# One transformer layer: SwiGLU FFNs, dilated and gated linear attention, cross-attention

A Trainium2 kernel in Tile, and a series of changes to it. Each change is traced through the code, then its result is given.

The kernel runs a half-step FFN, a middle phase of attention, gated linear attention and cross-attention, and a second half-step FFN. Weight groups arrive through `load` as DMAs on `SY` into raw tiles chosen by a place number from `places`; ScalarE and VectorE split each into `wh` and `wl`, and TensorE sums three products of the parts in PSUM. `strassen` forms two 512-column blocks of two weight groups in seven products, holding four raw tiles together, and adds further groups with `wgroup` and `whole`. The framework derives semaphores and slot releases from tile accesses, while `in_turn` keeps loads, casts and subtractions each in code order. Transposes and other follow-up work wait in `pend` and are emitted by `tick` between groups of matmuls.

## The inputs

The reference program's inputs, by name, type and shape:

~~~text
x: float32 [1, 256, 2048]
mem: float32 [1, 256, 2048]
ffn1_norm: float32 [1, 2048]
ffn1_w_gate: float32 [1, 2048, 5632]
ffn1_w_up: float32 [1, 2048, 5632]
ffn1_w_down: float32 [1, 5632, 2048]
mix_norm: float32 [1, 2048]
w_in: float32 [1, 2048, 6160]
attn_q_norm: float32 [1, 128]
attn_k_norm: float32 [1, 128]
gla_w_gate2: float32 [1, 16, 512]
gla_b_gate2: float32 [1, 512]
gla_out_norm: float32 [1, 256]
w_out: float32 [1, 2048, 2048]
xattn_norm: float32 [1, 2048]
mem_norm: float32 [1, 2048]
xattn_w_q: float32 [1, 2048, 512]
xattn_w_k: float32 [1, 2048, 512]
xattn_w_v: float32 [1, 2048, 512]
xattn_q_norm: float32 [1, 128]
xattn_k_norm: float32 [1, 128]
xattn_w_o: float32 [1, 512, 2048]
ffn2_norm: float32 [1, 2048]
ffn2_w_gate: float32 [1, 2048, 5632]
ffn2_w_up: float32 [1, 2048, 5632]
ffn2_w_down: float32 [1, 5632, 2048]
~~~

## The kernel

This version passes the check below.

~~~python
from contextlib import ExitStack
import concourse.bass as bass
import concourse.tile as tile
from concourse import mybir
from concourse.masks import make_identity
from concourse._compat import with_exitstack
F32 = mybir.dt.float32
F32R = mybir.dt.float32r
U32 = mybir.dt.uint32
AF = mybir.ActivationFunctionType
ALU = mybir.AluOpType
AX = mybir.AxisListType
PSUM = bass.MemoryType.PSUM
P = 128
S = 256
TT = S // P
D = 2048
NC = D // 512
FF = 5632
NF = FF // 512
EPS = 1e-6
NEG = 1e30
HD = 128
CH = 64
WPRI = 200
WARM = 10
WB = 4
PR0 = 10
PR1 = 9
ATT = 4
XK = 7
MEML = 3
SCD = 1
SCI = 1
ROPE = 8
XPRI = 170
MEM0 = 2
MEMS = 3
UB = 44
SB = 6
WRAW = 3
FRAW = 3
FWB = 3
PARTS = ((0, 1, 2, 3), (4, 5, 6, 7), (8, 9, 10))
@with_exitstack
def layer_kernel(ctx: ExitStack, tc: tile.TileContext, A: dict, out: bass.AP):
    nc = tc.nc
    V, SC, G, PE, SY = nc.vector, nc.scalar, nc.gpsimd, nc.tensor, nc.sync
    con = ctx.enter_context(tc.tile_pool(name="con", bufs=1))
    wp = ctx.enter_context(tc.tile_pool(name="wp", bufs=1))
    sp = ctx.enter_context(tc.tile_pool(name="sp", bufs=SB))
    st = ctx.enter_context(tc.tile_pool(name="st", bufs=16))
    pa = ctx.enter_context(tc.tile_pool(name="pa", bufs=4, space=PSUM))
    pm = ctx.enter_context(tc.tile_pool(name="pm", bufs=4, space=PSUM))
    phase = {}
    places = list(range(WRAW))
    def open_phase(name, half_step):
        phase.update(half_step=half_step, pool=tc.alloc_tile_pool(name=name, bufs=1, reuse_waits="tile"))
        for tag in ("wh", "wl"):
            if half_step:
                FT(tag, FWB, [P, 4, 512], F32R, tag)
            else:
                FT(tag, WB, [P, 2, 512], F32R, tag)
        if half_step:
            for i in range(WRAW, WRAW + FRAW):
                FT(f"raw{i}", 1, [P, 4, 512], F32, "raw")
                places.append(i)
            FT("h", 8, [P, 4, S], F32, "h")
    def raw_tile(place, shape):
        pool = wp if place < WRAW else phase["pool"]
        return pool.tile(shape, F32, tag=f"raw{place}", name="raw", bufs=1)
    def close_phase():
        places[:] = [i for i in places if i < WRAW]
        phase["pool"].release()
    def U(shape, dt, name):
        return phase["pool"].tile(shape, dt, tag="u", name=name, bufs=UB)
    def FT(tag, bufs, shape, dt, name):
        return phase["pool"].tile(shape, dt, tag=tag, name=name, bufs=bufs)
    def W2(shape, name, dt=F32):
        return sp.tile(shape, dt, tag="w", name=name)
    def ST(n, name):
        return st.tile([P, n], F32, tag="st", name=name)
    def PM(shape, name):
        return pm.tile(shape, F32, tag="ps", name=name)
    pend = []
    def later(n, fn):
        pend.append([n, fn])
    def tick():
        due = []
        for e in pend:
            e[0] -= 1
            if e[0] <= 0:
                due.append(e)
        for e in due:
            pend.remove(e)
            e[1]()
    issued = {}
    def in_turn(key, ins):
        if key in issued:
            tc.add_manual_dep(ins.ins, issued[key], mybir.DependencyInfo(
                mybir.DependencyClass.NoSync, mybir.DependencyReason.DATA), reason="weights in turn")
        issued[key] = ins.ins.name
    gain = con.tile([P, 82], F32, name="gain")
    xload, wload = [], []
    open_phase("half1", True)
    with tc.high_priority(100000):
        SY.dma_start(gain, A["gains"])
        for i, (W, g) in enumerate((("gate", 0), ("up", 0), ("gate", 1))):
            raw = raw_tile(i, [P, 4, 512])
            wload.append(raw)
            step = 2 if i else 1
            if i != 1:
                xr = FT("h", 8, [P, 4, S], F32, "xr")
                xload.append(xr)
            for k in range(0, 4, step):
                if i != 1:
                    SY.dma_start(xr[:, k:k + step], A["xT"][g, :, k:k + step])
                SY.dma_start(raw[:, k:k + step], A[f"ffn1_w_{W}"][0, g, :, k:k + step])
    xs = [con.tile([P, TT, 512], F32, name=f"x{c}") for c in range(NC)]
    def load(W, c, g):
        place = places.pop(0)
        if wload:
            return wload.pop(0), place
        with tc.high_priority(WPRI):
            raw = raw_tile(place, list(W.shape[-3:]))
            in_turn("load", SY.dma_start(raw, W[c, g]))
        return raw, place
    def split(wh, wl, src):
        return SC.copy(wh, src), V.tensor_sub(wl, src, wh.bitcast(F32))
    def wsplit(wh, wl, src):
        for key, ins in zip(("cast", "sub"), split(wh, wl, src)):
            in_turn(key, ins)
    def wgroup(W, c, g, fine=None, step=None):
        raw, place = load(W, c, g)
        places.append(place)
        n = W.shape[-1]
        kn = W.shape[-2]
        whole = phase["half_step"]
        m = kn if whole else kn // 2
        for h in range(1 if whole else 2):
            with tc.high_priority(WPRI):
                wh, wl = (FT(x, FWB if whole else WB, [P, m, n], F32R, x) for x in ("wh", "wl"))
                for i in range(0, m, step or m):
                    d = slice(i, i + (step or m))
                    if fine:
                        fine(m * h + i)
                    wsplit(wh[:, d], wl[:, d], raw[:, m * h + d.start:m * h + d.stop])
            ks = [(kn * g + m * h + kk, wh[:, kk], wl[:, kk]) for kk in range(m)]
            for i in range(0, m, kn // 2):
                yield ks[i:i + kn // 2]
    def mm3(acc, lhs, half, first, last, ts=range(TT), seeded=False):
        for t in ts:
            for i, (k, wh, wl) in enumerate(half):
                lh, ll = lhs(k, t)
                PE.matmul(acc[t], lh, wh, start=first and i == 0, stop=False, skip_group_check=seeded)
                PE.matmul(acc[t], lh, wl, start=False, stop=False, skip_group_check=seeded)
                PE.matmul(acc[t], ll, wh, start=False, stop=last and i == len(half) - 1, skip_group_check=seeded)
    def whole(acc, lhs, group, last):
        for i, j in ((0, 0), (1, 0), (0, 1)):
            for t in range(TT):
                for n, w in enumerate(group):
                    PE.matmul(acc[t], lhs(w[0], t)[i], w[1 + j], start=False,
                              stop=last and j == 1 and n == len(group) - 1, skip_group_check=True)
            if i or j:
                tick()
    def new_sums():
        return tuple(FT(n, 1, [P, 2, 4, S], F32R, n) for n in ("sh", "sl"))
    def sums_of(ga, gb):
        t0, t1 = slice(0, P), slice(P, S)
        sums = new_sums()
        fa, fb = (FT("h", 8, [P, 4, S], F32, n) for n in ("fa", "fb"))
        for f, (h, l) in ((fa, ga), (fb, gb)):
            V.tensor_add(f, h.bitcast(F32), l.bitcast(F32))
        V.tensor_sub(fb[:, :, t1], fa[:, :, t1], fb[:, :, t1])
        V.tensor_sub(fa[:, :, t1], fa[:, :, t0], fa[:, :, t1])
        V.tensor_sub(fa[:, :, t0], fb[:, :, t1], fa[:, :, t0])
        V.tensor_add(fb[:, :, t0], fb[:, :, t0], fa[:, :, t0])
        for i, f in enumerate((fa, fb)):
            split(*(x[:, i] for x in sums), f)
        return sums
    def product(acc, lhs, w, start):
        wh, wl = w
        first = start
        for i, j, w in ((0, 0, wh), (1, 0, wh), (0, 1, wl)):
            for k in range(4):
                PE.matmul(acc, lhs(k)[i], w[:, k], start=first, stop=j == 1 and k == 3, skip_group_check=not start)
                first = False
        tick()
    def strassen(Wl, cl, Wr, cr, lhs, ab, sums, groups, mid=None, last=False):
        a, b = ab
        (ral, pal), (rar, par) = load(Wl, cl, a), load(Wr, cr, a)
        (rbr, pbr), (rbl, pbl) = load(Wr, cr, b), load(Wl, cl, b)
        places.extend((pbl, par, pbr))
        def parts(src):
            with tc.high_priority(WPRI):
                wh, wl = (FT(x, FWB, [P, 4, 512], F32R, x) for x in ("wh", "wl"))
                wsplit(wh, wl, src)
            return wh, wl
        def add(dst, x, y):
            with tc.high_priority(WPRI):
                V.tensor_add(dst, x, y)
        def accumulate(dst, x):
            with tc.high_priority(WPRI):
                G.dma_start(dst, x, accum_op=ALU.add)
        def of(g, t):
            return lambda k: lhs(4 * g + k, t)
        def s_(i):
            g, t = ((1, 1), (0, 0), (0, 1), (1, 0))[i]
            return lambda k: tuple(x[:, g, k, t * P:(t + 1) * P] for x in sums)
        x, y = PM([P, 512], "x"), PM([P, 512], "y")
        c0l, c0r, c1r = (pa.tile([P, 512], F32, tag="acc", name="acc") for _ in range(3))
        product(x, of(a, 0), parts(ral), True)
        with tc.high_priority(WPRI):
            SC.copy(c0l, x)
        add(ral, ral, rar)
        accumulate(rar, rbr)
        product(y, s_(0), parts(ral), True)
        with tc.high_priority(WPRI):
            ys = W2([P, 512], "ys")
            SC.copy(ys, y)
        add(ral, ral, rbr)
        product(x, s_(1), parts(ral), False)
        with tc.high_priority(WPRI):
            V.tensor_sub(c0r, ys, x)
        product(c0l, of(b, 0), parts(rbl), False)
        accumulate(ral, rbl)
        product(x, s_(2), parts(rar), False)
        with tc.high_priority(WPRI):
            V.tensor_sub(c1r, ys, x)
        product(c0r, s_(3), parts(rbr), False)
        if mid:
            mid()
        accs = ((c0l, x), (c0r, c1r))
        for i, g in enumerate(groups):
            end = i == len(groups) - 1
            for j, (acc, W, c) in enumerate(zip(accs, (Wl, Wr), (cl, cr))):
                if last and end and j:
                    both = [w for half in wgroup(W, c, g) for w in half]
                    for t in range(TT):
                        mm3(acc, lhs, both, False, True, (t,), seeded=True)
                    break
                both = [w for half in wgroup(W, c, g) for w in half]
                whole(acc, lhs, both, end)
                if i == j == 0:
                    places.append(pal)
                    product(x, of(b, 1), parts(ral), False)
        return accs
    def proj(W, c, lhs, groups):
        n = W.shape[-1]
        acc = [pa.tile([P, n], F32, tag="acc", name="acc") for _ in range(TT)]
        groups = list(groups)
        for i, g in enumerate(groups):
            for h, half in enumerate(wgroup(W, c, g)):
                mm3(acc, lhs, half, i == 0 and h == 0, i == len(groups) - 1 and h == 1)
                tick()
        return acc
    def plain_pair(Wl, cl, Wr, cr, lhs, groups, fine=None):
        accs = tuple(tuple(pa.tile([P, 512], F32, tag="acc", name="acc") for _ in range(TT)) for _ in range(2))
        for i, g in enumerate(groups):
            for acc, W, c in zip(accs, (Wl, Wr), (cl, cr)):
                own = fine if i == 0 and acc is accs[0] else None
                for h, half in enumerate(wgroup(W, c, g, own, 1 if own else 2)):
                    mm3(acc, lhs, half, i == 0 and h == 0, i == len(groups) - 1 and h == 1)
                    tick()
                if fine and acc is accs[0] and g < NC - 1:
                    fine(4 * g + 4)
        return accs
    def split_from_psum(hi, lo, ps):
        SC.copy(hi, ps)
        V.tensor_sub(lo, ps, hi.bitcast(F32))
    xT = {}
    def xtiles(c):
        hi = con.tile([P, 4, S], F32R, name=f"xTh{c}", tag=f"xTh{c}")
        lo = con.tile([P, 4, S], F32R, name=f"xTl{c}", tag=f"xTl{c}")
        xT[c] = (hi, lo)
        return hi, lo
    def packed_load(src, k0, n):
        xr = U([P, n, S], F32, "xr")
        SY.dma_start(xr, src[k0 // 4, :, k0 % 4:k0 % 4 + n])
        return xr
    def packed(xr, k0, n, hi, lo, g0):
        if n == 1:
            SC.activation(xr[:, 0], xr[:, 0], AF.Copy, scale=gain[:, g0 + k0:g0 + k0 + 1])
        else:
            G.tensor_tensor(xr, xr, gain[:, g0 + k0:g0 + k0 + n].unsqueeze(2).broadcast_to([P, n, S]), op=ALU.mult)
        SC.copy(hi, xr)
        V.tensor_sub(lo, xr, hi.bitcast(F32))
    def sumsq(c, src, ss):
        for t in range(TT):
            junk = W2([P, 512], "junk")
            SC.activation(junk, src[:, t], AF.Square, accum_out=ss[:, t, c:c + 1])
    def norm_chunk(c, src, g0, ss):
        sumsq(c, src, ss)
        def turn():
            hi, lo = xtiles(c)
            for t in range(TT):
                tp = PM([P, 4, P], "tp")
                for j in range(4):
                    PE.transpose(tp[:, j], src[:, t, j * P:(j + 1) * P], ident)
                xg = W2([P, 4, P], "xg")
                V.tensor_tensor(xg, tp, gain[:, g0 + 4 * c:g0 + 4 * c + 4].unsqueeze(2).broadcast_to([P, 4, P]),
                                op=ALU.mult)
                sl = slice(t * P, (t + 1) * P)
                SC.copy(hi[:, :, sl], xg)
                V.tensor_sub(lo[:, :, sl], xg, hi[:, :, sl].bitcast(F32))
        later(1 + 2 * (c % 2), turn)
    def lhs_x(k, t):
        hi, lo = xT[k // 4]
        sl = slice(t * P, (t + 1) * P)
        return hi[:, k % 4, sl], lo[:, k % 4, sl]
    def rpow(dst, src):
        G.tensor_tensor(dst, src, mhalf[:, :src.shape[1]], op=ALU.pow)
    def rstd_of(ss, name):
        tot = ST(TT, name + "t")
        V.tensor_reduce(tot, ss, axis=AX.X, op=ALU.add)
        ms = ST(TT, name + "m")
        V.tensor_scalar(ms, tot, 1.0 / D, EPS, op0=ALU.mult, op1=ALU.add)
        r = con.tile([P, TT], F32, name=name)
        rpow(r, ms)
        return r
    def new_ss(name):
        return con.tile([P, TT, NC], F32, name=name)
    def ffn(pre, r, after, fine=None, last=False):
        wg, wu, wd = (A[f"{pre}_w_{n}"] for n in ("gate", "up", "down"))
        hT = {}
        def turn(f, hs):
            hi, lo = (FT("h", 8, [P, 4, S], F32R, n) for n in ("hTh", "hTl"))
            for t in range(TT):
                tp = PM([P, 4, P], "tp")
                for j in range(4):
                    PE.transpose(tp[:, j], hs[t][:, j * P:(j + 1) * P], ident)
                sl = slice(t * P, (t + 1) * P)
                with tc.high_priority(WPRI):
                    split_from_psum(hi[:, :, sl], lo[:, :, sl], tp)
            hT[f] = (hi, lo)
        def lhs_h(k, t):
            sl = slice(t * P, (t + 1) * P)
            return tuple(p[:, k % 4, sl] for p in hT[k // 4])
        sums = kept = None
        for part in PARTS:
            end = part is PARTS[-1]
            hsums = []
            def sums_h():
                with tc.high_priority(WPRI):
                    hsums.append(sums_of(hT[part[0]], hT[part[1]]))
            def sums_back():
                with tc.high_priority(WPRI):
                    hsums.append(new_sums())
                    for x, d in zip(hsums[-1], kept):
                        G.dma_start(x.bitcast(F32), d)
            for f in part:
                plain = sums is None
                if plain:
                    gate, upv = plain_pair(wg, f, wu, f, lhs_x, range(NC), fine)
                    with tc.high_priority(120):
                        sums = sums_of(xT[2], xT[3])
                    if callable(r):
                        r = r()
                else:
                    gate, upv = strassen(wg, f, wu, f, lhs_x, (2, 3), sums, (0, 1),
                                         mid=sums_h if f == part[-1] else None)
                sg, hs = [], []
                with tc.high_priority(WPRI):
                    for t in range(TT):
                        s = W2([P, 512], "sg")
                        SC.activation(s, gate[t], AF.Silu, scale=r[:, t:t + 1])
                        sg.append(s)
                    for t in range(TT):
                        h = W2([P, 512], "h")
                        V.scalar_tensor_tensor(h, upv[t], r[:, t:t + 1], sg[t], op0=ALU.mult, op1=ALU.mult)
                        hs.append(h)
                later(2, lambda f=f, hs=hs: turn(f, hs))
                if plain:
                    kept = [tc.dram_tile([P, 2, 4, S], F32, name=f"{pre}_{n}") for n in ("sh", "sl")]
                    for x, d in zip(sums, kept):
                        G.dma_start(d, x.bitcast(F32))
            for c in range(0, NC, 2):
                accs = strassen(wd, c, wd, c + 1, lhs_h, part[:2], hsums[0], part[2:],
                                mid=sums_back if c and not end else None, last=last and end and c == NC - 2)
                for d, acc in zip((c, c + 1), accs):
                    for t in range(TT):
                        V.scalar_tensor_tensor(xs[d][:, t], acc[t], 0.5, xs[d][:, t], op0=ALU.mult, op1=ALU.add)
                    if end:
                        after(d)
            sums = hsums[-1]
    def head_scale(acc, r, r2, t, scale_in, sign, name):
        sq = W2([P, 4, HD], "sq")
        SC.activation(sq, acc.rearrange("p (h d) -> p h d", d=HD), AF.Square)
        ss = ST(4, name + "s")
        V.tensor_reduce(ss, sq, axis=AX.X, op=ALU.add)
        ms = ST(4, name + "m")
        a, b = (1.0, HD * EPS) if scale_in else (1.0 / HD, EPS)
        V.tensor_scalar(ms, ss, r2[:, t:t + 1], None, op0=ALU.mult)
        V.tensor_scalar(ms, ms, a, b, op0=ALU.mult, op1=ALU.add)
        rs = ST(4, name + "r")
        rpow(rs, ms)
        f = ST(4, name + "f")
        V.tensor_scalar(f, rs, r[:, t:t + 1], sign, op0=ALU.mult, op1=ALU.mult)
        return f
    def squared(r, name):
        r2 = con.tile([P, TT], F32, name=name)
        V.tensor_mul(r2, r, r)
        return r2
    mhalf = con.tile([P, P], F32, name="mhalf")
    V.memset(mhalf, -0.5)
    warm = ST(1, "warm")
    SC.activation(warm, mhalf[:, 0:1], AF.Silu)
    wps = PM([P, P], "wps")
    for i in range(WARM):
        PE.matmul(wps, mhalf, mhalf, start=True, stop=True)
    ident = con.tile([P, P], F32, name="ident")
    make_identity(nc, ident)
    def first(k):
        if k < 4:
            if k == 0:
                xtiles(0)
            hi, lo = xT[0]
            packed(xload[0][:, k:k + 1], k, 1, hi[:, k:k + 1], lo[:, k:k + 1], 0)
            if k == 3:
                xload.pop(0)
        else:
            with tc.high_priority(WPRI):
                hi, lo = xtiles(k // 4)
                if xload:
                    xr = xload.pop(0)
                else:
                    xr = FT("h", 8, [P, 4, S], F32, "xr")
                    SY.dma_start(xr, A["xT"][k // 4])
                if k > 4:
                    for c in (k // 2 - 4, k // 2 - 3):
                        SY.dma_start(xs[c], A["x"][0, :, c * 512:(c + 1) * 512].rearrange("(t p) d -> p t d", p=P))
                for j in (0, 2):
                    packed(xr[:, j:j + 2], k + j, 2, hi[:, j:j + 2], lo[:, j:j + 2], 0)
    def load_x():
        ss1 = new_ss("ss1")
        for c in range(NC):
            with tc.high_priority(XPRI - 34 * c):
                sumsq(c, xs[c], ss1)
        return rstd_of(ss1, "r1")
    ss2 = new_ss("ss2")
    ffn("ffn1", load_x, lambda c: norm_chunk(c, xs[c], 16, ss2), fine=first)
    r2 = rstd_of(ss2, "r2")
    close_phase()
    open_phase("middle", False)
    win = A["w_in"]
    r2sq = squared(r2, "r2sq")
    rq = con.tile([P, TT], F32, name="rq")
    V.tensor_scalar(rq, r2, float(HD) ** -0.5, None, op0=ALU.mult)
    graw = U([P, 16, 16], F32, "graw")
    SY.dma_start(graw, A["w_rank"])
    ghl = U([P, 16, 32], F32R, "ghl")
    SC.copy(ghl[:, :, 0:16], graw)
    V.tensor_sub(ghl[:, :, 16:32], graw, ghl[:, :, 0:16].bitcast(F32))
    wg2 = U([33, 512], F32, "wg2")
    SY.dma_start(wg2, A["w_rank2"])
    glrT = U([33, S], F32, "glrT")
    G.memset(glrT[32:33, :], 1.0)
    keep = U([P, P], F32, "keep")
    G.memset(keep, 1.0)
    G.memset(keep.rearrange("p (c j) -> p c j", j=CH)[:, :, 0:1], 0.0)
    hm = con.tile([P, 2], F32, name="hm")
    G.memset(hm, 0.0)
    G.memset(hm[0:CH, 0:1], 1.0)
    G.memset(hm[CH:P, 1:2], 1.0)
    cm = U([P, P], U32, "cm")
    SY.dma_start(cm, A["c_chunk"])
    gon = U([P, 256], F32, "gon")
    SY.dma_start(gon, A["gla_out_norm"][0].partition_broadcast(P))
    cnt = U([P, 384], F32, "cnt")
    SY.dma_start(cnt, A["c_count"])
    off = U([P, 384], F32, "off")
    SY.dma_start(off, A["c_mask"])
    def per_t(name):
        return [U([P, 4, P], F32, name) for _ in range(TT)]
    eb, enb, edec = per_t("eb"), per_t("enb"), per_t("edec")
    qeT, keT, kdT = per_t("qeT"), per_t("keT"), per_t("kdT")
    def gated(which, c):
        acc = proj(win, c, lhs_x, range(4))
        sc_ = []
        for t in range(TT):
            qs = U([P, 512], F32, "qs")
            SC.activation(qs, acc[t], AF.Copy, scale=(rq if which == "q" else r2)[:, t:t + 1])
            sc_.append(qs)
        def turn():
            for t in range(TT):
                tp = PM([P, 4, P], "tp")
                for j in range(4):
                    PE.transpose(tp[:, j], sc_[t][:, j * P:(j + 1) * P], ident)
                if which == "q":
                    V.tensor_mul(qeT[t], tp, eb[t])
                else:
                    V.tensor_mul(keT[t], tp, enb[t])
                    V.tensor_mul(kdT[t], tp, edec[t])
        return turn
    q_turn = gated("q", 6)
    r2b = con.tile([P, TT, 32], F32, name="r2b")
    V.tensor_copy(r2b, r2.unsqueeze(2).broadcast_to([P, TT, 32]))
    gps = PM([32, S], "gps")
    for k in range(16):
        hi, lo = xT[k // 4]
        PE.matmul(gps, ghl[:, k], hi[:, k % 4], start=(k == 0), stop=False)
        PE.matmul(gps, ghl[:, k], lo[:, k % 4], start=False, stop=(k == 15))
    rps = PM([32, S], "rps")
    for t in range(TT):
        PE.matmul(rps[:, t * P:(t + 1) * P], r2b[:, t], ident, start=True, stop=True)
    rrow = W2([32, S], "rrow")
    SC.copy(rrow, rps)
    V.tensor_mul(glrT[0:32, :], gps, rrow)
    def decays():
        zps, lzs = [], []
        for t in range(TT):
            zp = PM([P, 4, P], "zp")
            for h in range(4):
                PE.matmul(zp[:, h], wg2[:, h * P:(h + 1) * P], glrT[:, t * P:(t + 1) * P], start=True, stop=True)
            zps.append(zp)
        for t in range(TT):
            lz = U([P, 4, P], F32, "lz")
            SC.activation(lz, zps[t], AF.Abs)
            lzs.append(lz)
        for t in range(TT):
            SC.activation(lzs[t], lzs[t], AF.Exp, scale=-1.0)
        for t in range(TT):
            SC.activation(lzs[t], lzs[t], AF.Ln, bias=1.0)
        for t in range(TT):
            la = U([P, 4, P], F32, "la")
            V.scalar_tensor_tensor(la, zps[t], 0.0, lzs[t], op0=ALU.min, op1=ALU.subtract)
            cb = U([P, 4, P], F32, "cb")
            for h in range(4):
                V.tensor_tensor_scan(cb[:, h], keep, la[:, h], 0.0, op0=ALU.mult, op1=ALU.add)
            cb4 = cb.rearrange("p h (c j) -> p (h c) j", j=CH)
            bd = U([P, 8, CH], F32, "bd")
            V.tensor_tensor(bd, cb4[:, :, CH - 1:CH].broadcast_to([P, 8, CH]), cb4, op=ALU.subtract)
            SC.activation(eb[t], cb, AF.Exp, scale=1.0 / 16.0)
            SC.activation(enb[t], cb, AF.Exp, scale=-1.0 / 16.0)
            SC.activation(edec[t].rearrange("p h (c j) -> p (h c) j", j=CH), bd, AF.Exp, scale=1.0 / 16.0)
    later(1, decays)
    later(7, q_turn)
    k_turn = gated("k", 7)
    kd = []
    def kd_turn():
        for t in range(TT):
            tp = PM([P, 4, P], "tp")
            for j in range(4):
                PE.transpose(tp[:, j], kdT[t][:, j], ident)
            for c in range(2 if t == 0 else 1):
                k_ = U([P, 4, P], F32, "kd")
                SC.activation(k_, tp, AF.Copy, scale=hm[:, c:c + 1])
                kd.append(k_)
    at = per_t("at")
    for t in range(TT):
        G.memset(at[t], 0.0)
    def gated_scores():
        for t in range(TT):
            ap = PM([P, 4, P], "ap")
            for h in range(4):
                PE.matmul(ap[:, h], keT[t][:, h], qeT[t][:, h], start=True, stop=True)
            V.copy_predicated(at[t], cm.unsqueeze(1).broadcast_to([P, 4, P]), ap)
    later(1, k_turn)
    later(3, gated_scores)
    later(4, kd_turn)
    vg = [[U([P, 512], F32, "vg") for _ in range(TT)] for _ in range(2)]
    og = [[U([P, 512], F32, "og") for _ in range(TT)] for _ in range(2)]
    sts = {}
    orr = {}
    def states(p2):
        for c in range(3):
            t, j = c // 2, c % 2
            dsp = PM([P, 2, 256], "dsp")
            for hh in range(2):
                PE.matmul(dsp[:, hh], kd[c][:, 2 * p2 + hh], vg[p2][t][:, hh * 256:hh * 256 + 256], start=True, stop=True)
            sh = U([P, 2, 256], F32, "sh")
            if c == 0:
                SC.copy(sh, dsp)
            else:
                for hh in range(2):
                    V.scalar_tensor_tensor(sh[:, hh], sts[p2, c - 1][:, hh],
                                           eb[t][:, 2 * p2 + hh, j * CH + CH - 1:j * CH + CH], dsp[:, hh],
                                           op0=ALU.mult, op1=ALU.add)
            sts[p2, c] = sh
    def outputs(p2):
        oss = ST(4, "oss")
        for t in range(TT):
            op = PM([P, 2, 256], "op")
            for hh in range(2):
                h = 2 * p2 + hh
                PE.matmul(op[:, hh], at[t][:, h], vg[p2][t][:, hh * 256:hh * 256 + 256], start=True, stop=True)
                for c in (2 * t, 2 * t + 1):
                    if c:
                        rows = slice((c % 2) * CH, (c % 2) * CH + CH)
                        PE.matmul(op[rows, hh], qeT[t][:, h, rows], sts[p2, c - 1][:, hh], start=False,
                                  stop=False, skip_group_check=True)
            SC.copy(og[p2][t], op.rearrange("p a b -> p (a b)"))
            for hh in range(2):
                junk = W2([P, 256], "junk")
                SC.activation(junk, og[p2][t][:, hh * 256:hh * 256 + 256], AF.Square,
                              accum_out=oss[:, 2 * t + hh:2 * t + hh + 1])
        om = ST(4, "om")
        V.tensor_scalar(om, oss, 1.0 / 256, EPS, op0=ALU.mult, op1=ALU.add)
        rr = con.tile([P, 4], F32, name=f"orr{p2}")
        rpow(rr, om)
        orr[p2] = rr
    for p2 in range(2):
        acc = proj(win, 8 + p2, lhs_x, range(4))
        for t in range(TT):
            SC.activation(vg[p2][t], acc[t], AF.Copy, scale=r2[:, t:t + 1])
        later(1, lambda p2=p2: states(p2))
        later(3, lambda p2=p2: outputs(p2))
    mT = {}
    def gate_turn(p2, o2s):
        for t in range(TT):
            hi = U([P, 4, P], F32R, "mTh")
            lo = U([P, 4, P], F32R, "mTl")
            tp = PM([P, 4, P], "tp")
            for j in range(4):
                PE.transpose(tp[:, j], o2s[t][:, j * P:(j + 1) * P], ident)
            split_from_psum(hi, lo, tp)
            mT[2 + p2, t] = (hi, lo)
    for p2 in range(2):
        acc = proj(win, 10 + p2, lhs_x, range(4))
        o2s = []
        for t in range(TT):
            sr = W2([P, 2, 256], "sr")
            SC.activation(sr, acc[t].rearrange("p (a b) -> p a b", b=256), AF.Silu, scale=r2[:, t:t + 1])
            gs_ = W2([P, 2, 256], "gsr")
            G.tensor_tensor(gs_, sr, gon.unsqueeze(1).broadcast_to([P, 2, 256]), op=ALU.mult)
            o2 = U([P, 512], F32, "o2")
            for hh in range(2):
                vs = slice(hh * 256, hh * 256 + 256)
                V.scalar_tensor_tensor(o2[:, vs], og[p2][t][:, vs], orr[p2][:, 2 * t + hh:2 * t + hh + 1], gs_[:, hh],
                                       op0=ALU.mult, op1=ALU.mult)
            o2s.append(o2)
        later(2, lambda p2=p2, o2s=o2s: gate_turn(p2, o2s))
    gb = W2([P, 4, HD], "gb")
    SY.dma_start(gb.rearrange("p a d -> p (a d)"), A["rope_gains"].partition_broadcast(P))
    tab = per_t("tab")
    for t in range(TT):
        SY.dma_start(tab[t], A["c_rope"][t * P:(t + 1) * P])
        G.tensor_tensor(tab[t], tab[t], gb, op=ALU.mult)
    T = {}
    pn = {}
    def roped(which, g, i, c):
        acc = proj(win, c, lhs_x, range(4))
        qns = []
        for t in range(TT):
            f = head_scale(acc[t], r2, r2sq, t, which == "q", 1.0, which)
            un = W2([P, 4, 2, 64], "un")
            for h in range(4):
                SC.activation(un[:, h].rearrange("p s d -> p (s d)"), acc[t][:, h * HD:(h + 1) * HD], AF.Copy,
                              scale=f[:, h:h + 1])
            a_ = tab[t][:, 2 * i].unsqueeze(1).broadcast_to([P, 4, HD])
            t1 = W2([P, 4, HD], "t1")
            G.tensor_tensor(t1, un.rearrange("p h s d -> p h (s d)"), a_, op=ALU.mult)
            t2 = W2([P, 4, 2, 64], "t2")
            for s in range(2):
                b_ = tab[t][:, 2 * i + 1, 64 * s:64 * s + 64].unsqueeze(1).broadcast_to([P, 4, 64])
                V.tensor_tensor(t2[:, :, s], un[:, :, 1 - s], b_, op=ALU.mult)
            qn = U([P, 4, HD], F32, "qn")
            V.tensor_add(qn, t1, t2.rearrange("p h s d -> p h (s d)"))
            qns.append(qn)
        def turn():
            for h0 in (0, 2):
                tp = PM([P, 2, TT, P], "tp")
                for j in range(2):
                    for t in range(TT):
                        PE.transpose(tp[:, j, t], qns[t][:, h0 + j], ident)
                dst = U([P, 2, S], F32, which + "T")
                SC.copy(dst, tp.rearrange("p a t d -> p a (t d)"))
                T[which, g, h0] = dst
        later(ROPE, turn)
    def scores(g, h0):
        qT, kT = T["q", g, h0], T["k", g, h0]
        for j in range(2):
            h = h0 + j
            sc = PM([P, 384], "sc")
            PE.matmul(sc[:, 0:128], qT[:, j, 0:128], kT[:, j, 0:128], start=True, stop=True)
            PE.matmul(sc[:, 128:384], qT[:, j, 128:256], kT[:, j, :], start=True, stop=True)
            s_ = W2([P, 384], "s_")
            mn = ST(2, "mn")
            den = ST(2, "den")
            p_ = W2([P, 384], "p_")
            pc = U([P, 384], F32, "pc")
            for t, sl in ((0, slice(0, 128)), (1, slice(128, 384))):
                V.tensor_tensor_reduce(s_[:, sl], sc[:, sl], off[:, sl], 1.0, 3e38, ALU.add, ALU.min, mn[:, t:t + 1])
                SC.activation(p_[:, sl], s_[:, sl], AF.Exp, bias=mn[:, t:t + 1], scale=-1.0)
                V.scalar_tensor_tensor(pc[:, sl], p_[:, sl], 1.0, cnt[:, sl], op0=ALU.mult, op1=ALU.mult,
                                       accum_out=den[:, t:t + 1])
            rd = ST(2, "rd")
            V.reciprocal(rd, den)
            for t, sl in ((0, slice(0, 128)), (1, slice(128, 384))):
                SC.activation(pc[:, sl], pc[:, sl], AF.Copy, scale=rd[:, t:t + 1])
            pn[g, h] = pc
    def probs_turn(g):
        for h in range(4):
            tp = PM([P, 3, P], "tp")
            for j in range(3):
                PE.transpose(tp[:, j], pn[g, h][:, j * P:(j + 1) * P], ident)
            pT = U([P, 3, P], F32, "pT")
            SC.copy(pT, tp)
            pn[g, h] = pT
    def attend(g, va):
        for h0 in (0, 2):
            hi = U([P, 2, S], F32R, "mTh")
            lo = U([P, 2, S], F32R, "mTl")
            op = PM([P, 2, S], "op")
            for j in range(2):
                h = h0 + j
                hs = slice(h * HD, (h + 1) * HD)
                PE.matmul(op[:, j], va[0][:, hs], pn[g, h][:, 0:2].rearrange("p a b -> p (a b)"), start=True, stop=False)
                PE.matmul(op[:, j, 128:256], va[1][:, hs], pn[g, h][:, 2], start=False, stop=True)
            split_from_psum(hi, lo, op)
            mT[g, "h", h0] = (hi, lo)
    def values(g):
        acc = proj(win, 4 + g, lhs_x, range(4))
        va = []
        for t in range(TT):
            v_ = U([P, 512], F32, "va")
            SC.activation(v_, acc[t], AF.Copy, scale=r2[:, t:t + 1])
            va.append(v_)
        later(ATT, lambda: attend(g, va))
    def lhs_m(k, t):
        g = k // 4
        if g >= 2:
            return tuple(p[:, k % 4] for p in mT[g, t])
        return tuple(p[:, k % 2, t * P:(t + 1) * P] for p in mT[g, "h", k % 4 // 2 * 2])
    roped("q", 0, 0, 0)
    roped("k", 0, 1, 2)
    later(ROPE + SCD, lambda: scores(0, 0))
    later(ROPE + SCD + SCI, lambda: scores(0, 2))
    roped("q", 1, 0, 1)
    later(PR0, lambda: probs_turn(0))
    roped("k", 1, 1, 3)
    later(ROPE + SCD, lambda: scores(1, 0))
    later(ROPE + SCD + SCI, lambda: scores(1, 2))
    ssm = new_ss("ssm")
    mm = {}
    def mem_chunk(c):
        xrs = [packed_load(A["memT"], 4 * c + j, 2) for j in (0, 2)]
        def split():
            for j in (0, 2):
                hi = U([P, 2, S], F32R, "memh")
                lo = U([P, 2, S], F32R, "meml")
                packed(xrs[j // 2], 4 * c + j, 2, hi, lo, 48)
                mm[2 * c + j // 2] = (hi, lo)
        later(MEML, split)
    def mem_sq(c):
        for t in range(TT):
            mr = U([P, 512], F32, "mr")
            SY.dma_start(mr, A["mem"][0, t * P:(t + 1) * P, c * 512:(c + 1) * 512])
            junk = W2([P, 512], "junk")
            SC.activation(junk, mr, AF.Square, accum_out=ssm[:, t, c:c + 1])
    def lhs_mem(k, t):
        return tuple(p[:, k % 2, t * P:(t + 1) * P] for p in mm[k // 2])
    for c in range(NC):
        later(MEM0 + MEMS * c, lambda c=c: mem_chunk(c))
    values(0)
    later(PR1, lambda: probs_turn(1))
    values(1)
    for c in range(NC):
        later(1 + c, lambda c=c: mem_sq(c))
    def heads_T(acc, r, rsq, which, gcol, n):
        uns = []
        for t in range(TT):
            f = head_scale(acc[t], r, rsq, t, which == "q", -1.0 if which == "q" else 1.0, "x" + which)
            un = U([P, 4, HD], F32, "un")
            for h in range(4):
                SC.activation(un[:, h], acc[t][:, h * HD:(h + 1) * HD], AF.Copy, scale=f[:, h:h + 1])
            uns.append(un)
        def turn():
            for h0 in (0, 2):
                tp = PM([P, 2, TT, P], "tp")
                for j in range(2):
                    for t in range(TT):
                        PE.transpose(tp[:, j, t], uns[t][:, h0 + j], ident)
                dst = U([P, 2, S], F32, which + "T")
                SC.activation(dst, tp.rearrange("p a t d -> p a (t d)"), AF.Copy, scale=gain[:, gcol:gcol + 1])
                T["x" + which, h0] = dst
        later(n, turn)
    acc = proj(A["xattn_w_k"], 0, lhs_mem, range(4))
    rm = rstd_of(ssm, "rm")
    rmsq = squared(rm, "rmsq")
    heads_T(acc, rm, rmsq, "k", 81, XK)
    ss3 = new_ss("ss3")
    for c in range(NC):
        acc = proj(A["w_out"], c, lhs_m, (2, 3, 0, 1))
        for t in range(TT):
            V.tensor_add(xs[c][:, t], acc[t], xs[c][:, t])
        norm_chunk(c, xs[c], 32, ss3)
    r3 = rstd_of(ss3, "r3")
    r3sq = squared(r3, "r3sq")
    acc = proj(A["xattn_w_q"], 0, lhs_x, range(4))
    heads_T(acc, r3, r3sq, "q", 80, 3)
    xp = {}
    def xscores(h0):
        for h in (h0, h0 + 1):
            sc = PM([P, TT, S], "sc")
            for t in range(TT):
                PE.matmul(sc[:, t], T["xq", h0][:, h - h0, t * P:(t + 1) * P], T["xk", h0][:, h - h0], start=True, stop=True)
            mn = ST(2, "mn")
            V.tensor_reduce(mn, sc, axis=AX.X, op=ALU.min)
            den = ST(2, "den")
            p_ = U([P, TT, S], F32, "p_")
            for t in range(TT):
                SC.activation(p_[:, t], sc[:, t], AF.Exp, bias=mn[:, t:t + 1], scale=-1.0, accum_out=den[:, t:t + 1])
            rd = ST(2, "rd")
            V.reciprocal(rd, den)
            for t in range(TT):
                V.tensor_scalar(p_[:, t], p_[:, t], rd[:, t:t + 1], None, op0=ALU.mult)
            xp[h] = p_
    def xprobs_turn(h0):
        for h in (h0, h0 + 1):
            tp = PM([P, 2, TT, P], "tp")
            for t in range(TT):
                for j in range(2):
                    PE.transpose(tp[:, j, t], xp[h][:, t, j * P:(j + 1) * P], ident)
            pT = U([P, 2, S], F32, "pT")
            SC.copy(pT, tp.rearrange("p a b c -> p a (b c)"))
            xp[h] = pT
    later(4, lambda: xscores(0))
    later(5, lambda: xscores(2))
    later(6, lambda: xprobs_turn(0))
    later(7, lambda: xprobs_turn(2))
    ox = {}
    def xattend(h0, vm):
        hi = U([P, 2, S], F32R, "oh")
        lo = U([P, 2, S], F32R, "ol")
        op = PM([P, 2, S], "op")
        for a in range(2):
            for j in range(2):
                PE.matmul(op[:, a], vm[:, j, a * HD:(a + 1) * HD], xp[h0 + a][:, j], start=(j == 0), stop=(j == 1))
        split_from_psum(hi, lo, op)
        ox[h0 // 2] = (hi, lo)
    def lhs_o(k, t):
        return tuple(p[:, k % 2, t * P:(t + 1) * P] for p in ox[k // 2])
    for hv in range(2):
        acc = proj(A["xattn_w_v"], hv, lhs_mem, range(2))
        vm = U([P, TT, 256], F32, "vm")
        for t in range(TT):
            SC.activation(vm[:, t], acc[t], AF.Copy, scale=rm[:, t:t + 1])
        later(3 if hv == 0 else 1, lambda hv=hv, vm=vm: xattend(2 * hv, vm))
    ss4 = new_ss("ss4")
    wo = A["xattn_w_o"]
    for c in range(0, NC, 2):
        pair = (c, c + 1)
        acc = {d: [pa.tile([P, 512], F32, tag="acc", name="acc") for _ in range(TT)] for d in pair}
        gens = {d: wgroup(wo, d, 0) for d in pair}
        for h in range(2):
            for d in pair:
                mm3(acc[d], lhs_o, next(gens[d]), h == 0, h == 1)
                tick()
        for d in pair:
            for t in range(TT):
                V.tensor_add(xs[d][:, t], acc[d][t], xs[d][:, t])
            norm_chunk(d, xs[d], 64, ss4)
    r4 = rstd_of(ss4, "r4")
    close_phase()
    def store(c):
        for t in range(TT):
            SC.dma_start(out[0, t * P:(t + 1) * P, c * 512:(c + 1) * 512], xs[c][:, t])
    open_phase("half2", True)
    ffn("ffn2", r4, store, last=True)
    close_phase()
    assert not pend
def _pack(w, n=512):
    import numpy as np
    w = np.asarray(w)
    kn = 2048 // n
    K, N = w.shape
    return np.ascontiguousarray(w.reshape(K // (P * kn), kn, P, N // n, n).transpose(3, 0, 2, 1, 4))
def _columns(x):
    import numpy as np
    return np.ascontiguousarray(np.asarray(x).T.reshape(NC, 4, P, S).transpose(0, 2, 1, 3))
def _layouts(a):
    import numpy as np
    a = {k: np.asarray(v) for k, v in a.items()}
    r = {"x": a["x"], "mem": a["mem"], "xT": _columns(a["x"][0]), "memT": _columns(a["mem"][0])}
    for n in ("ffn1_w_gate", "ffn1_w_up", "ffn1_w_down", "w_out", "xattn_w_q", "xattn_w_k", "xattn_w_o",
              "ffn2_w_gate", "ffn2_w_up", "ffn2_w_down"):
        r[n] = _pack(a[n][0])
    r["xattn_w_v"] = _pack(a["xattn_w_v"][0], 256)
    r["w_in"] = _pack(a["w_in"][0][:, :6144])
    r["w_rank"] = np.ascontiguousarray(a["w_in"][0][:, 6144:].reshape(16, P, 16).transpose(1, 0, 2))
    r["w_rank2"] = np.concatenate([a["gla_w_gate2"][0], a["gla_w_gate2"][0], a["gla_b_gate2"]], axis=0)
    cols = [a[n][0].reshape(16, P).T for n in ("ffn1_norm", "mix_norm", "xattn_norm", "mem_norm", "ffn2_norm")]
    cols += [a[n].T for n in ("xattn_q_norm", "xattn_k_norm")]
    r["gains"] = np.ascontiguousarray(np.concatenate(cols, axis=1))
    r["gla_out_norm"] = a["gla_out_norm"]
    g = []
    for n in ("attn_q_norm", "attn_k_norm"):
        v = a[n][0]
        g += [v, v[64:], v[:64]]
    r["rope_gains"] = np.concatenate(g)
    return r
def _constants():
    import numpy as np
    half = HD // 2
    inv = np.float32(10000.0) ** (-np.arange(half, dtype=np.float32) / np.float32(half))
    ang = np.arange(S, dtype=np.float32)[:, None] * inv.astype(np.float32)[None, :]
    cos, sin = np.cos(ang), np.sin(ang)
    a, b = np.concatenate([cos, cos], 1), np.concatenate([-sin, sin], 1)
    rope = np.stack([-a, -b, a, b], axis=1).astype(np.float32)
    i, j = np.arange(S)[:, None], np.arange(S)[None, :]
    cnt = np.zeros((S, S), np.float32)
    for w, r in ((128, 1), (512, 4), (2048, 16)):
        cnt += (j <= i) & ((i - j) % r == 0) & ((i - j) // r <= w // r)
    cnt = np.concatenate([cnt[:P, :P], cnt[P:]], axis=1)
    mask = np.where(cnt > 0, 0.0, NEG).astype(np.float32)
    k, q = np.arange(P)[:, None], np.arange(P)[None, :]
    chunk = ((k <= q) & (k // CH == q // CH)).astype(np.uint32)
    return {"c_rope": rope, "c_count": cnt, "c_mask": mask, "c_chunk": chunk}
def kernel(**inputs):
    import numpy as _np
    import concourse.bacc as _bacc
    import concourse.tile as _tile
    from concourse import mybir as _mybir
    from concourse.bass_utils import run_bass_kernel_spmd as _run
    nc = _bacc.Bacc("TRN2", target_bir_lowering=False, num_devices=1)
    arrays, args = {}, {}
    for name, a in list(_layouts(inputs).items()) + list(_constants().items()):
        a = _np.ascontiguousarray(a)
        arrays[f"in_{name}_dram"] = a
        args[name] = nc.dram_tensor(f"in_{name}_dram", a.shape, _mybir.dt.from_np(a.dtype), kind="ExternalInput").ap()
    out = nc.dram_tensor("out_0_dram", (1, S, D), F32, kind="ExternalOutput").ap()
    with _tile.TileContext(nc) as tc:
        layer_kernel(tc, args, out)
    r = _run(nc, [arrays], core_ids=[0])
    return r.results[0]["out_0_dram"]
~~~

## The check

Each version is built for the chip and then run in the instruction-level simulator with its race detector on. The run must end, and the outputs must be finite and agree with the reference within bounds. A version can fail by a data race (a PSUM bank conflict among them), a semaphore race, a deadlock, NaN or inf, wrong values, a read of memory that it has not written, or a refusal by the build. The simulator fills memory that was never written with NaN and refuses most reads of bytes that still belong to an earlier tile. Tile gives a tile its slot at its first write; tiles of one tag take their slots in the order in which the code first writes them, while other ready work may be reordered; a deadlock over slots is found when the kernel is built.

## Change 1, to the kernel above

~~~diff
--- before.py
+++ after.py
@@ -47,30 +47,24 @@
     nc = tc.nc
     V, SC, G, PE, SY = nc.vector, nc.scalar, nc.gpsimd, nc.tensor, nc.sync
     con = ctx.enter_context(tc.tile_pool(name="con", bufs=1))
-    wp = ctx.enter_context(tc.tile_pool(name="wp", bufs=1))
+    wp = ctx.enter_context(tc.tile_pool(name="wp", bufs=3))
     sp = ctx.enter_context(tc.tile_pool(name="sp", bufs=SB))
     st = ctx.enter_context(tc.tile_pool(name="st", bufs=16))
     pa = ctx.enter_context(tc.tile_pool(name="pa", bufs=4, space=PSUM))
     pm = ctx.enter_context(tc.tile_pool(name="pm", bufs=4, space=PSUM))
     phase = {}
-    places = list(range(WRAW))
     def open_phase(name, half_step):
-        phase.update(half_step=half_step, pool=tc.alloc_tile_pool(name=name, bufs=1, reuse_waits="tile"))
+        phase.update(half_step=half_step, loads=0,
+                     pool=tc.alloc_tile_pool(name=name, bufs=1, reuse_waits="tile"))
         for tag in ("wh", "wl"):
             if half_step:
                 FT(tag, FWB, [P, 4, 512], F32R, tag)
             else:
                 FT(tag, WB, [P, 2, 512], F32R, tag)
         if half_step:
-            for i in range(WRAW, WRAW + FRAW):
-                FT(f"raw{i}", 1, [P, 4, 512], F32, "raw")
-                places.append(i)
+            FT("raw", FRAW, [P, 4, 512], F32, "raw")
             FT("h", 8, [P, 4, S], F32, "h")
-    def raw_tile(place, shape):
-        pool = wp if place < WRAW else phase["pool"]
-        return pool.tile(shape, F32, tag=f"raw{place}", name="raw", bufs=1)
     def close_phase():
-        places[:] = [i for i in places if i < WRAW]
         phase["pool"].release()
     def U(shape, dt, name):
         return phase["pool"].tile(shape, dt, tag="u", name=name, bufs=UB)
@@ -106,7 +100,7 @@
     with tc.high_priority(100000):
         SY.dma_start(gain, A["gains"])
         for i, (W, g) in enumerate((("gate", 0), ("up", 0), ("gate", 1))):
-            raw = raw_tile(i, [P, 4, 512])
+            raw = wp.tile([P, 4, 512], F32, tag="raw", name="raw")
             wload.append(raw)
             step = 2 if i else 1
             if i != 1:
@@ -118,21 +112,26 @@
                 SY.dma_start(raw[:, k:k + step], A[f"ffn1_w_{W}"][0, g, :, k:k + step])
     xs = [con.tile([P, TT, 512], F32, name=f"x{c}") for c in range(NC)]
     def load(W, c, g):
-        place = places.pop(0)
         if wload:
-            return wload.pop(0), place
+            phase["loads"] += 1
+            return wload.pop(0)
+        kn, n = W.shape[-2:]
         with tc.high_priority(WPRI):
-            raw = raw_tile(place, list(W.shape[-3:]))
+            nth = phase["loads"]
+            phase["loads"] += 1
+            if phase["half_step"] and nth % 6 >= 3:
+                raw = FT("raw", FRAW, [P, kn, n], F32, "raw")
+            else:
+                raw = wp.tile([P, kn, n], F32, tag="raw", name="raw")
             in_turn("load", SY.dma_start(raw, W[c, g]))
-        return raw, place
+        return raw
     def split(wh, wl, src):
         return SC.copy(wh, src), V.tensor_sub(wl, src, wh.bitcast(F32))
     def wsplit(wh, wl, src):
         for key, ins in zip(("cast", "sub"), split(wh, wl, src)):
             in_turn(key, ins)
     def wgroup(W, c, g, fine=None, step=None):
-        raw, place = load(W, c, g)
-        places.append(place)
+        raw = load(W, c, g)
         n = W.shape[-1]
         kn = W.shape[-2]
         whole = phase["half_step"]
@@ -188,9 +187,8 @@
         tick()
     def strassen(Wl, cl, Wr, cr, lhs, ab, sums, groups, mid=None, last=False):
         a, b = ab
-        (ral, pal), (rar, par) = load(Wl, cl, a), load(Wr, cr, a)
-        (rbr, pbr), (rbl, pbl) = load(Wr, cr, b), load(Wl, cl, b)
-        places.extend((pbl, par, pbr))
+        ral, rar = load(Wl, cl, a), load(Wr, cr, a)
+        rbr, rbl = load(Wr, cr, b), load(Wl, cl, b)
         def parts(src):
             with tc.high_priority(WPRI):
                 wh, wl = (FT(x, FWB, [P, 4, 512], F32R, x) for x in ("wh", "wl"))
@@ -242,7 +240,6 @@
                 both = [w for half in wgroup(W, c, g) for w in half]
                 whole(acc, lhs, both, end)
                 if i == j == 0:
-                    places.append(pal)
                     product(x, of(b, 1), parts(ral), False)
         return accs
     def proj(W, c, lhs, groups):
~~~

The change drops the `places` list and its one-slot tags, and lets `load` rotate through a three-slot `raw` tag in `wp` and another in the phase pool, chosen by `phase["loads"]`. Two things are to be checked: whether every `load` in `strassen` reuses a slot whose last reader, `parts(ral)` included, comes earlier in the code, and whether the preloaded `wload` tiles fit the count's rotation.

In `strassen` the four loads have counts n to n+3, and the first `wgroup` takes n+4 before `product(x, of(b, 1), parts(ral), False)` casts `ral` for the last time. `rar`, `rbr` and `rbl` are last read before `mid`, and in a half-step phase a `wgroup` tile is read by its `wsplit` before the first yield. Under `nth % 6 >= 3` three counts go to `wp` and three to the phase pool, with three slots each. No load before n+6 can need the slot of `ral`, and even n+5 stands after the last `parts(ral)`. Every slot wait points to earlier code.

The preload fills `wp` with gate 0, up 0, gate 1, the order in which `plain_pair` asks. Each pop adds one to `phase["loads"]`, so these are counts 0, 1, 2, which the rule itself places in `wp`; count 3 opens the phase pool. The tile named in `open_phase` is never written and takes no slot. The middle phase uses `wp` alone and has at most two raw tiles open in code order, in the `gens` over `wo`.

Verdict: it passes the check.

Result: the version passed the check.

## Change 2, on top of change 1

~~~diff
--- before.py
+++ after.py
@@ -38,7 +38,6 @@
 MEMS = 3
 UB = 44
 SB = 6
-WRAW = 3
 FRAW = 3
 FWB = 3
 PARTS = ((0, 1, 2, 3), (4, 5, 6, 7), (8, 9, 10))
@@ -423,16 +422,14 @@
                 else:
                     xr = FT("h", 8, [P, 4, S], F32, "xr")
                     SY.dma_start(xr, A["xT"][k // 4])
-                if k > 4:
-                    for c in (k // 2 - 4, k // 2 - 3):
-                        SY.dma_start(xs[c], A["x"][0, :, c * 512:(c + 1) * 512].rearrange("(t p) d -> p t d", p=P))
                 for j in (0, 2):
                     packed(xr[:, j:j + 2], k + j, 2, hi[:, j:j + 2], lo[:, j:j + 2], 0)
     def load_x():
         ss1 = new_ss("ss1")
         for c in range(NC):
             with tc.high_priority(XPRI - 34 * c):
-                sumsq(c, xs[c], ss1)
+                SY.dma_start(xs[c], A["x"][0, :, c * 512:(c + 1) * 512].rearrange("(t p) d -> p t d", p=P))
+            sumsq(c, xs[c], ss1)
         return rstd_of(ss1, "r1")
     ss2 = new_ss("ss2")
     ffn("ffn1", load_x, lambda c: norm_chunk(c, xs[c], 16, ss2), fine=first)
~~~

The change removes `WRAW`, moves the loads of `xs` from `first` into `load_x`, and takes `sumsq` out of the high-priority block. Two things are to be checked: whether each `xs[c]` is written in full before `sumsq` and the later updates read it, and whether those loads on `SY` can finish without waiting on weight loads that themselves need `r1`.

Each `xs[c]` is `[P, TT, 512]`, and the moved `SY.dma_start(xs[c], ...)` brings 256 rows by 512 columns as `p t d`, which is the whole tile. `sumsq(c, xs[c], ss1)` follows it in the code and reads `src[:, 0]` and `src[:, 1]`, so the read depends on that write. The residual updates in `ffn` come after `r = r()`, so they too follow. `first` never read `xs`, and no line still uses `WRAW`.

The four `x{c}` tiles have their own slots in `con` and are first written here, so these DMAs wait for no release, and `in_turn("load", ...)` chains only weight loads. Of the next weight loads, counts 8 to 13 take the slots of counts 2 to 7, read by `wsplit` inside `plain_pair`, without `r1`. Count 14 takes the slot of count 12, whose cast stands in turn behind work on `c0l`; that bank is freed by the `Silu` that reads `r1`. Such a load depends on the `xs` DMAs through `r1`, becomes ready only after them, and they depend on no later load.

Verdict: it passes the check.

Result: the version passed the check.

## Change 3, on top of change 1

~~~diff
--- before.py
+++ after.py
@@ -38,7 +38,6 @@
 MEMS = 3
 UB = 44
 SB = 6
-WRAW = 3
 FRAW = 3
 FWB = 3
 PARTS = ((0, 1, 2, 3), (4, 5, 6, 7), (8, 9, 10))
@@ -117,9 +116,8 @@
             return wload.pop(0)
         kn, n = W.shape[-2:]
         with tc.high_priority(WPRI):
-            nth = phase["loads"]
             phase["loads"] += 1
-            if phase["half_step"] and nth % 6 >= 3:
+            if phase["half_step"] and phase["loads"] % 2:
                 raw = FT("raw", FRAW, [P, kn, n], F32, "raw")
             else:
                 raw = wp.tile([P, kn, n], F32, tag="raw", name="raw")
@@ -185,7 +183,7 @@
                 PE.matmul(acc, lhs(k)[i], w[:, k], start=first, stop=j == 1 and k == 3, skip_group_check=not start)
                 first = False
         tick()
-    def strassen(Wl, cl, Wr, cr, lhs, ab, sums, groups, mid=None, last=False):
+    def strassen(Wl, cl, Wr, cr, lhs, ab, sums, groups, mid=None, last=False, ahead=None):
         a, b = ab
         ral, rar = load(Wl, cl, a), load(Wr, cr, a)
         rbr, rbl = load(Wr, cr, b), load(Wl, cl, b)
~~~

The change removes `WRAW`, makes `load` alternate between the phase pool and `wp` by the parity of `phase["loads"]`, and gives `strassen` an unused `ahead` parameter. Two things are to be checked: whether no load needs the slot of `ral` before the code reaches `product(x, of(b, 1), parts(ral), False)`, and whether the three preloaded tiles, all in `wp`, fit the alternation that follows.

The first gate/up pair uses eight loads, and a `strassen` uses eight, or six when it has one further group, so in a half-step phase each `strassen` starts at an odd count, first 9. `ral` is then 9 in the phase pool, `rar` 10 in `wp`, `rbr` 11 in the phase pool, `rbl` 12 in `wp`. The first `wgroup` takes 13, again in the phase pool. That pool has `FRAW` = 3 slots, so 9, 11 and 13 fit together; 13 takes the slot of 7, split in `plain_pair`. `product(x, of(b, 1), parts(ral), False)` follows. Load 14 is in `wp`, and no load before 15 can need the slot of `ral`. Later calls repeat this, since three loads of one parity span six counts.

The popped tiles hold the three `wp` slots and raise the count to 3. Load 4 is even and takes the slot of gate 0, 6 that of up 0, 8 that of gate 1; each was split earlier in the code. The phase pool starts empty with 5, 7, 9. The middle phase uses only `wp`, with at most two raw tiles open. No line reads `ahead` or `WRAW`.

Verdict: it passes the check.

Result: the version passed the check.

## Change 4, on top of change 1

~~~diff
--- before.py
+++ after.py
@@ -38,7 +38,6 @@
 MEMS = 3
 UB = 44
 SB = 6
-WRAW = 3
 FRAW = 3
 FWB = 3
 PARTS = ((0, 1, 2, 3), (4, 5, 6, 7), (8, 9, 10))
@@ -47,7 +46,7 @@
     nc = tc.nc
     V, SC, G, PE, SY = nc.vector, nc.scalar, nc.gpsimd, nc.tensor, nc.sync
     con = ctx.enter_context(tc.tile_pool(name="con", bufs=1))
-    wp = ctx.enter_context(tc.tile_pool(name="wp", bufs=3))
+    wp = ctx.enter_context(tc.tile_pool(name="wp", bufs=1))
     sp = ctx.enter_context(tc.tile_pool(name="sp", bufs=SB))
     st = ctx.enter_context(tc.tile_pool(name="st", bufs=16))
     pa = ctx.enter_context(tc.tile_pool(name="pa", bufs=4, space=PSUM))
~~~

The change removes the constant `WRAW` and lowers the `wp` pool from three buffers to one. Two things are to be checked: whether the three preloaded `raw` tiles can be written and read in turn through the slots of `wp`, and whether the tiles `strassen` holds together, `ral`, `rar`, `rbr` and `rbl`, can all have slots at once under `nth % 6`.

With `bufs=1` the tag `raw` of `wp` has one slot. Gate 0 takes it; up 0 waits for the `wsplit` of gate 0, and gate 1 for that of up 0. Those splits need their own raw tile, the splits before them and free `wh` and `wl` slots, and nothing later, so the preload passes in turn.

`plain_pair` uses counts 0 to 7. The first `strassen` takes `ral` at 8, and 8 % 6 = 2 puts it in `wp`. `rar`, `rbr` and `rbl` are 9, 10, 11, remainders 3, 4, 5, in the three phase slots whose earlier tiles are split. The four do have slots together. The break is at the next load: the first `wgroup` has count 12, remainder 0, so it needs the single `wp` slot, held by `ral`.

The circle closes so. Load 12 waits for `ral` to be released. That waits for the last `parts(ral)`, which the code places after this `wgroup`. The cast in `parts(ral)` is chained by `in_turn` behind the cast of the `wgroup`, and that cast reads the tile load 12 must write. One slot, one holder, and neither can move.

Verdict: it deadlocks.

Result: the version deadlocked.

~~~text
DeadlockException: Deadlock detected!
Tile raw_615 (needed by I-616, InstDMACopy from kernel.py::125) is waiting for a slot of tag 'raw' (without tag= or offset=, a tile's tag is its name) of pool 'wp' (bufs=1); all of that tag's slots are held by raw_481.
If the tiles on a line above must be live at the same time, raise bufs= for their tag or give some of them another tag.
  line 919, in kernel: with _tile.TileContext(nc) as tc:
~~~
